# A change to a kernel

A Trainium2 kernel in raw Bass. Each change is traced through the code before it is run; then its result is given, and at the end why.

## The inputs

From the reference program:

~~~python
D_MODEL = 1024
BATCH = 1
SEQ = 256
DEPTH = 1
HG_HEADS = 4
HG_KDIM = 128
HG_VDIM = 128
HG_F = HG_HEADS * HG_KDIM
HG_V = HG_HEADS * HG_VDIM
HG_CHUNK = 64
MLA_HEADS = 8
MLA_NOPE = 64
MLA_ROPE = 32
MLA_VDIM = 64
MLA_QK = MLA_NOPE + MLA_ROPE
MLA_Q_RANK = 256
MLA_KV_RANK = 128
ATTN_BLOCK = 128
ROPE_THETA = 10000.0
N_GROUPS = 8
EXPERTS_PER_GROUP = 8
N_EXPERTS = N_GROUPS * EXPERTS_PER_GROUP
TOP_K = 2
D_EXPERT = 256
MOE_BLOCK = 128
PLE_DIM = 256
EPS = 1e-6
IN_WIDTHS = (HG_F, HG_F, HG_F, HG_V, HG_V, MLA_Q_RANK, MLA_KV_RANK, MLA_ROPE, D_MODEL, D_MODEL)
D_IN = HG_F * 3 + HG_V * 2 + MLA_Q_RANK + MLA_KV_RANK + MLA_ROPE + 2 * D_MODEL
GRID_W = 64
CTX_LEN = 256
CONV_W = 1024
CONV_K = 3
N_HEADS = 16
HEAD_DIM = 64
ATTN_W = N_HEADS * HEAD_DIM
WIN_ROWS_MAX = 8
WIN_COLS = 16
ROPE_BASE = 10000.0
N_BRANCH = 2
IN_SIZES = [CONV_W] * 4 + [ATTN_W] * 4 + [D_MODEL] * N_BRANCH
IN_COLS = sum(IN_SIZES)
K_OFF = 4 * CONV_W + ATTN_W
V_END = 4 * CONV_W + 3 * ATTN_W
def setup_inputs(seed=0):
    out = dict(first_inputs(seed))
    for name, value in second_inputs(seed + 1).items():
        if name != "x":
            out[name + "_2"] = value
    return out
def setup_inputs(seed=0):
    import zlib
    import numpy as np
    out = dict(_drawn_inputs(seed))
    spreads = {}
    factors = {'mla_qa_norm': 3.095,
     'mla_kva_norm': 3.132,
     'q_norm': 4.651,
     'k_norm': 4.314,
     'b_rg': 13.382,
     'b_re': 24.449,
     'conv_b_2': 8.0,
     'rpb_2': 31.596,
     'hg_lb': 3.985,
     'ln_ple': 4.85,
     'b_mod_2': 3.412,
     'post_g_2': 3.894}
    for name, (base, spread) in spreads.items():
        noise = np.random.default_rng([zlib.crc32(name.encode()), seed]).standard_normal(out[name].shape)
        drawn = base * np.exp(spread * noise) if base else spread * noise
        out[name] = __import__('jax').numpy.asarray(drawn.astype(out[name].dtype))
    for name, factor in factors.items():
        out[name] = (out[name] * factor).astype(out[name].dtype)
    return out
~~~

## The kernel

This version passes the check below. Parts that the changes do not touch are left out, as marked.

~~~python
from contextlib import ExitStack
import numpy as np
import concourse.bass as bass
from concourse import mybir
F32 = mybir.dt.float32
I32 = mybir.dt.int32
U8 = mybir.dt.uint8
ALU = mybir.AluOpType
ACT = mybir.ActivationFunctionType
AX_X = mybir.AxisListType.X
P = 128
T = 256
TT = T // P
D = 1024
DK = D // P
# ... lines 16 to 19 left out
QK = NOPE + ROPE
QR, KVR = 256, 128
NG, EPG = 8, 8
FE = 256
SLOT = 64
# ... lines 25 to 30 left out
TOEP = (2 * GW - 1) * ROWS
RING = 8
LEVELS = [128, 64, 32, 16, 8, "base_fwd", "base_bwd", "diag"]
GLA_BANKS = (0, 4, 6)
# ... lines 35 to 41 stand in the diff
CONST_COLS, _at = {}, 0
for _name, _n in (("ident", 128), ("ustrict", 128), ("ones", 256), ("rot", 128), ("cosT", 256), ("sinT", 256),
                  ("winmask", 256), ("flip", 128), ("invfreq", 16), ("iota_slot", 128), ("rev8", 8), ("pick2", 2), ("row0", 128), ("round_id", ROUNDS)):
    CONST_COLS[_name] = (_at, _n)
# ... lines 46 to 92 left out
def build(nc, a, out):
    with ExitStack() as ctx:
        sems = {}
        def S(name):
            if name not in sems:
                sems[name] = ctx.enter_context(nc.semaphore(name))
            return sems[name]
        def sb(name, shape, dt=F32):
            return ctx.enter_context(nc.sbuf_tensor(name, shape, dt))
        ring = sb("ring", [P, RING, 2048])
        X = sb("X", [P, TT, D])
        HN = sb("HN", [P, TT, D])
        HT = sb("HT", [P, DK, T])
# ... lines 106 to 112 left out
        RW = sb("RW", [P, DK, 72])
        LNM = sb("LNM", [P, DK])
# ... lines 115 to 119 left out
        def small(*shape):
            n = int(np.prod(shape))
            v = SM[:, sm_at[0]:sm_at[0] + n]
            sm_at[0] += n
            if len(shape) == 2:
                v = v.rearrange("p (a b) -> p a b", a=shape[0])
            if len(shape) == 3:
                v = v.rearrange("p (a b c) -> p a b c", a=shape[0], b=shape[1])
            return v
# ... lines 129 to 140 left out
        def const(name):
            at, n = CONST_COLS[name]
            return CST[:, at:at + n]
        def vec(name, k=0, n=1):
            at = VEC_ROWS[name][0] + k
            return VEC[:, at:at + n]
        def over(ap, *shape):
            return ap.to_broadcast([P] + list(shape))
        ident = const("ident")
# ... lines 150 to 154 left out
        GATE = area(7168, 16, T)
# ... lines 156 to 181 left out
        PTR = area(5632, 2, T)
# ... lines 183 to 186 left out
        SEL = area(E0, TT, P)
# ... lines 188 to 193 left out
        LGT = area(E0 + 3072, TT, 72)
# ... lines 195 to 220 left out
        ss = {n: small(2) for n in ("x", "hm", "ctx", "ple", "two", "y")}
        rs = {n: small(2) for n in ss}
        SSL, RSL = small(4), small(4)
        SS2, SSY = small(TT, 4), small(TT, 4)
        SSH, RSH = small(32), small(32)
        SSO, RSO = small(8), small(8)
        ANG, CS, SN = small(TT, 16), small(TT, 16), small(TT, 16)
# ... lines 228 to 233 stand in the diff
        DLT, E2W, DEN, W1, W2 = small(2), small(2), small(2), small(2), small(2)
        WT = small(TT, 8)
        WPR = small(EPG // 2)
        CNT, NR, ENDS, STA = small(8), small(8), small(8), small(8)
        RK, POS = small(TT, 8), small(2)
        TAB = small(ROUNDS, 8)
        TABR = small(ROUNDS)
        B = [ctx.enter_context(nc.psum_tensor(f"bank{i}", [P, 512], F32)) for i in range(8)]
        def wcols(w, c0, n, k=DK):
            return w[0].rearrange("(k p) n -> p k n", p=P)[:, :, c0:c0 + n], k, n
# ... lines 244 to 246 left out
        def fill(src, name, feature=True, ncols=256):
            fills.append(src)
            k, n = src[1], src[2]
            for c0 in range(0, n, ncols):
                results.append((name, len(fills) - 1, c0, feature, min(ncols, n - c0)))
        fill(wcols(w_in, COL_CQ, 256), name="cq", feature=False)
        fill(wcols(w_in, COL_CKV, 160), name="ckv", feature=False)
# ... lines 254 to 264 left out
        for c in range(8):
            fill(wcols(w_in, COL_GA + 256 * c, 256), name="gate")
        for c in range(4):
            fill(wcols(w_in2, C_K + 256 * c, 256), name="kc")
        for c in range(4):
            fill(wcols(w_in2, C_V + 256 * c, 256), name="vc", feature=False)
        for c in range(2):
# ... lines 272 to 281 stand in the diff
            fill(wcols(a["w_ple_gate"], 256 * c, 256), name="ple", feature=False)
        for name, col, feature in (("zb", C_ZB, True), ("ga", C_GA, True), ("gb", C_GB, True), ("za", C_ZA, True),
                                   ("b", C_B, True), ("c", C_C, True), ("xin", C_X, True), ("q2", C_Q, True),
                                   ("k2", C_K, True), ("v2", C_V, False)):
            for c in range(4):
                fill(wcols(w_in2, col + 256 * c, 256), name=name, feature=feature)
# ... lines 288 to 295 left out
        of = {}
# ... lines 297 to 303 left out
        emptied, _n = {}, {"dve": 0, "act": 0}
# ... lines 305 to 348 left out
        def c_slot(f):
            return (C_BASE + f - NA) % RING
        def slot_of(f):
            return f % RING if f < NA else c_slot(f)
# ... lines 353 to 359 stand in the diff
        def nth(tag, seq=NORMS):
            return seq.index(tag) + 1
        block = ctx.enter_context(nc.Block())
        @block.sync
        def _(sp):
            sp.dma_start(X[:], a["x"][0].rearrange("(t p) d -> p t d", p=P)).then_inc(S("x_in"), 16)
# ... lines 366 to 379 left out
            sp.wait_ge(S("early_in"), EARLY)
# ... lines 381 to 386 left out
            def expert_dma(j, g, extra=False):
# ... lines 388 to 390 left out
                if kind == "down":
                    src = a["w2"][0, bass.ds(g * EPG + e, 1), :, :].rearrange("o (c p) n -> p (o c) n", p=P)
                    sp.dma_start(dst.rearrange("p (c n) -> p c n", c=2), src).then_inc(arrived, 16)
                else:
# ... lines 395 to 401 stand in the diff
                    sp.wait_ge(S("res_a"), last_result[NA - MRING + j] + 1)
                expert_dma(j, 0, extra=j in EXTRA)
            for j in range(MRING + len(EXTRA), NM):
# ... lines 405 to 420 left out
            for t in range(TT):
                sp.wait_ge(S("final"), t + 1)
                sp.dma_start(out[0, t * P:t * P + P, :], HN[:, t, :]).then_inc(S("stored"), 16)
# ... lines 424 to 430 left out
        def _(pe):
# ... lines 432 to 435 left out
            def product(i, act, first=None, parts=(0, 1)):
                name, f, c0, feature, n = results[i]
                if first is None and 0 in parts:
                    wait_bank(i)
                if c0 == 0 and 0 in parts:
                    wait_slot(pe, f)
                w, bank = slot_view(f), bank_of(i)
                k_n = fills[f][1]
                for part in parts:
                    for k in range(k_n):
                        if feature:
                            mm = pe.matmul(bank[:, part * T:part * T + T], w[:, k, c0 + part * P:c0 + part * P + P],
                                           act[:, k, :], start=(k == 0), stop=(k == k_n - 1))
                        else:
                            mm = pe.matmul(bank[:, part * 256:part * 256 + n], act[:, k, part * P:part * P + P],
                                           w[:, k, c0:c0 + n], start=(k == 0), stop=(k == k_n - 1))
                if 1 in parts:
                    mm.then_inc(S(ready_sem(i)[0]), 1)
            def products(name, act):
                for i in of[name]:
                    product(i, act)
            def turn_rows(src, first_bank=4):
                for k in range(DK):
                    for t in range(TT):
                        mm = pe.transpose(B[first_bank + k // 2][:, (k % 2) * T + t * P:(k % 2) * T + t * P + P], src(k, t), ident)
                    if k % 2 == 1:
                        mm.then_inc(S("turned"), 1)
            def cols(tile):
                return lambda k, t: tile[:, t, k * P:k * P + P]
            pe.wait_ge(S("early_in"), EARLY)
            pe.wait_ge(S("early_in"), EARLY)
            pe.transpose(B[0][:, 0:NVEC], VROW[0:NVEC, :], ident[0:NVEC, 0:NVEC]).then_inc(S("vec_ps"), 1)
            pe.wait_ge(S("normed"), nth("x", NORMED))
# ... lines 469 to 553 left out
            for i in range(of["gate"][0] - 4, of["gate"][0]):
                pe.wait_ge(S("emptied_" + emptied[i][0]), emptied[i][1])
# ... lines 556 to 562 left out
            pe.wait_ge(S("normed"), nth("ctx", NORMED))
# ... lines 564 to 603 left out
            products("yb", OTM)
            pe.wait_ge(S("normed"), nth("o", NORMED))
            for c in range(GH):
                for t in range(TT):
                    mm = pe.transpose(B[6 + c // 2][:, (c % 2) * T + t * P:(c % 2) * T + t * P + P],
                                      OO[:, t, c, :], ident)
# ... lines 610 to 641 stand in the diff
                    if j in EXTRA:
                        pe.wait_ge(S("arr_extra"), 16 * len(EXTRA))
                    else:
                        pe.wait_ge(S(f"arr_m{n}"), slot_after[j])
# ... lines 646 to 649 left out
            def moe_round(r, first=False):
                def at(n, k):
                    return r * n + k
                pe.wait_ge(S("sel"), at(1, 1))
                if not first:
                    pe.wait_ge(S("moe_x"), r)
                for k in range(DK):
                    for t in range(TT):
                        mm = pe.matmul(B[0][:, k * SLOT:k * SLOT + SLOT], HN[:, t, k * P:k * P + P], SEL[:, t, 0:SLOT],
# ... lines 659 to 668 stand in the diff
                    if p >= 2:
                        pe.wait_ge(S("hid"), at(PAIRS, p - 1))
                    js = [moe_index[("up", 2 * p + e, 0)] for e in range(2)]
                    for j in js:
# ... lines 673 to 682 left out
                def turn_hidden(p):
                    pe.wait_ge(S("hid"), at(PAIRS, p + 1))
# ... lines 685 to 687 left out
                def down(p):
                    pe.wait_ge(S("hht"), at(PAIRS, p + 1))
                    for e in range(2):
# ... lines 691 to 693 left out
                        for c in range(2):
                            for half in range(2):
                                mm = pe.matmul(B[5][half * SLOT:half * SLOT + SLOT, :],
                                               HHT[:, p % 2, c, e * SLOT:e * SLOT + SLOT], w[:, c, half * 512:half * 512 + 512],
                                               start=(p == 0 and e == 0 and c == 0),
# ... lines 699 to 704 stand in the diff
                    turn_hidden(p)
                    down(p)
                pe.wait_ge(S("yy"), at(1, 1))
                for t in range(TT):
                    for half in range(2):
                        rows = slice(half * SLOT, half * SLOT + SLOT)
                        mm = pe.matmul(B[2 * t + half][:, :], STR[rows, t * P:t * P + P], YY[rows, :], start=True, stop=True)
                mm.then_inc(S("scat_ps"), 1)
            for i in range(NRA - 4, NRA):
                pe.wait_ge(S("emptied_" + emptied[i][0]), emptied[i][1])
            pe.wait_ge(S("normed"), nth("hm", NORMED))
# ... lines 716 to 726 left out
            pe.wait_ge(S("normed"), nth("two", NORMED))
# ... lines 728 to 731 left out
            def rotate(m):
                i = (of["q2"] + of["k2"])[m]
                pe.wait_ge(S("emptied_act"), emptied[i][1])
# ... lines 735 to 747 left out
            for i in of["v2"]:
                pe.wait_ge(S("emptied_" + emptied[i][0]), emptied[i][1])
            products("yconv", YA)
            for i in of["yconv"]:
                pe.wait_ge(S("emptied_" + emptied[i][0]), emptied[i][1])
# ... lines 753 to 794 left out
        def _(act):
            def sumsq(src, tag):
                for t in range(TT):
                    ins = nc.scalar.activation(HN[:, t, :], src[:, t, :], ACT.Square, accum_out=ss[tag][:, t:t + 1])
                ins.then_inc(S("sumsq"), 1)
            def turned(tag, done, gain):
                for k in range(4, 8):
                    if k % 2 == 0:
                        act.wait_ge(S("turned"), 4 * nth(tag, TURNS) - 3 + k // 2)
                    nc.scalar.activation(HT[:, k, :], B[4 + k // 2][:, (k % 2) * T:(k % 2) * T + T], ACT.Copy,
                                         scale=gain(k)).then_inc(S(done), 1)
            act.wait_ge(S("x_in"), 16)
            sumsq(X, "x")
            act.dma_start(QKN[:, 0, :], a["q_norm"][0].partition_broadcast(P)).then_inc(S("small_in"), 16)
            act.dma_start(QKN[:, 1, :], a["k_norm"][0].partition_broadcast(P)).then_inc(S("small_in"), 16)
            act.dma_start(ONB[:], a["hg_onorm"][0].partition_broadcast(P)).then_inc(S("small_in"), 16)
            act.dma_start(POSI[:], a["positions"].rearrange("o (t p) -> p (o t)", p=P),
                          allow_slow_non_contiguous=True).then_inc(S("small_in"), 16)
            act.dma_start(MSF, a["masks"].rearrange("p a b -> p (a b)"))\
# ... lines 814 to 821 stand in the diff
            act.wait_ge(S("vec"), 1)
            turned("x", "hT_act", lambda k: vec("ln_mix", k))
            act.dma_start(HN[:], a["ctx_2"][0].rearrange("(t p) d -> p t d", p=P)).then_inc(S("ctx_in"), 16)
            act.wait_ge(S("cc"), 1)
            nc.scalar.activation(CSG, CC[:, :, 0:2], ACT.Sigmoid).then_inc(S("sig_c"), 1)
            act.wait_ge(S("emptied_dve"), emptied[of["ckv"][0]][1])
# ... lines 828 to 831 left out
            ins.then_inc(S("sumsq"), 1)
# ... lines 833 to 845 left out
            ins.then_inc(S("sumsq"), 1)
            for n, i in enumerate(of["ukv"]):
                wait_result(act, i)
                nc.scalar.activation(KV[:, :, 256 * n:256 * n + 256], bank_of(i)[:, :].rearrange("p (t c) -> p t c", t=TT),
                                     ACT.Copy).then_inc(S("emptied_act"), 1)
            for i in range(of["q"][0], of["gate"][0]):
# ... lines 852 to 857 left out
                elif name == "v":
                    nc.scalar.activation(V[:, :, 256 * n:256 * n + 256], bank_of(i)[:, :].rearrange("p (t c) -> p t c", t=TT),
                                         ACT.Copy).then_inc(S("emptied_act"), 1)
# ... lines 861 to 863 left out
                else:
                    if n >= 2:
                        act.wait_ge(S("mod_sum"), n - 1)
                    nc.scalar.activation(MRW[:, n % 2, :], bank_of(i)[:, 0:256], ACT.Copy).then_inc(S("emptied_act"), 1)
                if i == of["mod"][3]:
                    act.wait_ge(S("sumsq"), nth("ctx"))
                    act.wait_ge(S("emptied_dve"), emptied[of["uq"][-1]][1])
                    nc.scalar.activation(SQ[:, 0], QKM[:, 0].rearrange("p t (h d) -> p (t h) d", h=MH), ACT.Square)
                    act.wait_ge(S("km"), 1)
                    nc.scalar.activation(SQ[:, 1], QKM[:, 1].rearrange("p t (h d) -> p (t h) d", h=MH), ACT.Square)\
                      .then_inc(S("sumsq"), 1)
            act.wait_ge(S("fgate"), 1)
            nc.scalar.activation(SF[:, :, :], SF[:, :, :], ACT.Ln).then_inc(S("logf"), 1)
            for h in range(0, MH, 2):
                act.wait_ge(S("qkT_ps"), h + 1)
                nc.scalar.activation(QKT[0:QK, h, :], B[4 + h % 4][0:QK, :], ACT.Copy).then_inc(S("qkT_even"), 1)
            scale = QK ** -0.5
# ... lines 881 to 885 left out
            def context_values(n):
                i = of["vc"][n]
                wait_result(act, i)
                nc.scalar.activation(VC[:, :, 256 * n:256 * n + 256], bank_of(i)[:, :].rearrange("p (t c) -> p t c", t=TT),
                                     ACT.Copy).then_inc(S("emptied_act"), 1)
# ... lines 891 to 920 left out
            act.wait_ge(S("emptied_act"), emptied[of["kc"][-1]][1])
            act.dma_start(KC.rearrange("p a t -> p (a t)"), HN[:].rearrange("p a t -> p (a t)")).then_inc(S("kc_in"), 16)
# ... lines 923 to 928 left out
            nc.scalar.activation(OSQ, OO.rearrange("p t h v -> p (t h) v"), ACT.Square).then_inc(S("sumsq"), 1)
            act.wait_ge(S("ogT_ps"), 1)
            for c in range(2):
                ins = nc.scalar.activation(OTG[:, 2 * c:2 * c + 2, :].rearrange("p a t -> p (a t)"), B[6 + c][:, :], ACT.Copy)
            ins.then_inc(S("ogT"), 1)
# ... lines 934 to 961 stand in the diff
                    nc.scalar.activation(SGM[:, p % 2], B[3 + p % 2][:, 0:FE], ACT.Sigmoid).then_inc(S("moe_sig"), 1)
                sigmoid(0)
                for p in range(PAIRS):
                    if p + 1 < PAIRS:
                        sigmoid(p + 1)
                    act.wait_ge(S("hht_ps"), at(PAIRS, p + 1))
                    nc.scalar.activation(HHT[:, p % 2].rearrange("p c s -> p (c s)"), B[6 + p % 2][:, 0:2 * P], ACT.Copy)\
                      .then_inc(S("hht"), 1)
                act.wait_ge(S("moe_used"), at(NM, NM))
                nc.scalar.activation(YY, B[5][:, :], ACT.Copy).then_inc(S("yy"), 1)
# ... lines 972 to 979 left out
            def square_two(n):
                act.wait_ge(S("ple_x"), n + 1)
                for t in range(TT):
                    ins = nc.scalar.activation(HN[:, t, 256 * n:256 * n + 256], X[:, t, 256 * n:256 * n + 256], ACT.Square,
                                               accum_out=SS2[:, t, n:n + 1])
                return ins
            act.wait_ge(S("sumsq"), nth("ple"))
            for n, i in enumerate(of["ple"]):
# ... lines 988 to 990 left out
                if n == 0:
                    act.wait_ge(S("rms"), nth("ple"))
                for t in range(TT):
                    ins = nc.scalar.activation(SG[:, n % 2, t, :], bank_of(i)[:, t * 256:t * 256 + 256], ACT.Sigmoid,
                                               scale=rs["ple"][:, t:t + 1])
# ... lines 996 to 998 left out
            square_two(3).then_inc(S("sumsq"), 1)
# ... lines 1000 to 1012 left out
            for n, i in enumerate(of["c"]):
                wait_result(act, i)
                nc.scalar.activation(UC[:, 2 * n:2 * n + 2, 1:T + 1], bank_of(i)[:, :].rearrange("p (a t) -> p a t", a=2),
                                     ACT.Copy).then_inc(S("emptied_act"), 1)
            for m, i in enumerate(of["q2"] + of["k2"]):
# ... lines 1018 to 1020 left out
                nc.scalar.activation(RAW[:, m % 2, :], bank_of(i)[:, :], ACT.Copy).then_inc(S("emptied_act"), 1)
            act.wait_ge(S("conv"), 8)
            for n, i in enumerate(of["v2"]):
                wait_result(act, i)
                nc.scalar.activation(V2[:, :, 256 * n:256 * n + 256], bank_of(i)[:, :].rearrange("p (t c) -> p t c", t=TT),
                                     ACT.Copy).then_inc(S("emptied_act"), 1)
            act.wait_ge(S("roped"), 8)
            def exp2(n):
# ... lines 1029 to 1031 left out
                nc.scalar.activation(PR2[:, n % 3, :], B[2 + n % 3][:, :], ACT.Exp, bias=NMX2[:, n % 2:n % 2 + 1],
                                     accum_out=SUM2[:, n % 2:n % 2 + 1]).then_inc(S("na_p"), 1)
# ... lines 1034 to 1043 left out
            for n, i in enumerate(of["wo"]):
                act.wait_ge(S("emptied_dve"), emptied[i][1])
                for t in range(TT):
                    ins = nc.scalar.activation(HN[:, t, 256 * n:256 * n + 256], bank_of(i)[:, t * 256:t * 256 + 256], ACT.Square,
                                               accum_out=SSY[:, t, n:n + 1])
# ... lines 1049 to 1162 left out
        def _(dve):
            V_ = nc.vector
            links = [0]
            def link(ins):
                links[0] += 1
                ins.then_inc(S("dve_chain"), 1)
                dve.wait_ge(S("dve_chain"), links[0])
# ... lines 1170 to 1181 left out
            def turned(tag, done, gain, ks=range(4), bias=None, first_bank=4):
                for k in ks:
                    if k % 2 == 0:
                        dve.wait_ge(S("turned"), 4 * nth(tag, TURNS) - 3 + k // 2)
                    src = B[first_bank + k // 2][:, (k % 2) * T:(k % 2) * T + T]
                    if bias is None:
                        V_.tensor_scalar(HT[:, k, :], src, gain(k), None, ALU.mult).then_inc(S(done), 1)
                    else:
                        V_.tensor_scalar(HT[:, k, :], src, gain(k), bias(k), ALU.mult, ALU.add).then_inc(S(done), 1)
# ... lines 1191 to 1194 left out
            V_.tensor_copy(VEC[:], B[0][:, 0:NVEC]).then_inc(S("vec"), 1)
            dve.wait_ge(S("vec"), 1)
            at = VEC_ROWS["hg_lb"][0]
# ... lines 1198 to 1228 left out
            V_.tensor_copy(CQ[:, :, :], tiles(i)).then_inc(S("emptied_dve"), 1)
            i = of["ckv"][0]
            wait_result(dve, i)
            V_.tensor_copy(CK[:, :, :], tiles(i)[:, :, 0:160]).then_inc(S("emptied_dve"), 1)
# ... lines 1233 to 1250 left out
                V_.tensor_scalar(CQT[:, c, :], B[4][:, c * T:c * T + T], vec("mla_qa_norm", c), None, ALU.mult)
            V_.tensor_scalar(CKT, B[5][:, 0:T], vec("mla_kva_norm"), None, ALU.mult).then_inc(S("latT"), 1)
            for n, i in enumerate(of["uq"]):
                wait_result(dve, i)
                V_.tensor_copy(QKM[:, 0, :, 256 * n:256 * n + 256], tiles(i)).then_inc(S("emptied_dve"), 1)
# ... lines 1256 to 1297 left out
            scale = QK ** -0.5
# ... lines 1299 to 1317 left out
                V_.tensor_tensor_scan(FC[:, h, :], const("ones"), SF[:, h, :], 0.0, ALU.mult, ALU.add)
                ins = V_.tensor_tensor_scan(BX[:, h, 1:T], const("ones")[:, 0:T - 1], SF[:, GH + h, 0:T - 1], 0.0,
                                            ALU.mult, ALU.add)
# ... lines 1321 to 1366 left out
            dve.wait_ge(S("sumsq"), nth("o"))
            link(V_.tensor_reduce(SSO, OSQ, AX_X, ALU.add))
            V_.tensor_scalar(SSO, SSO, 1.0 / GK, EPS, ALU.mult, ALU.add).then_inc(S("mean_sq"), 1)
            dve.wait_ge(S("rms"), nth("o"))
            dve.wait_ge(S("small_in"), SMALL)
# ... lines 1372 to 1378 left out
            dve.wait_ge(S("emptied_act"), emptied[of["gate"][-1]][1])
            for n, i in enumerate(of["yb"]):
                wait_result(dve, i)
                V_.tensor_tensor(pair(8, n), pair(8, n), bank_of(i)[:, :], ALU.mult).then_inc(S("emptied_dve"), 1)
            for n, i in enumerate(of["ya"]):
                wait_result(dve, i)
# ... lines 1385 to 1402 stand in the diff
            rev = over(const("rev8").unsqueeze(1), TT, 8)
            def first_max(v, mx, onehot):
                link(V_.tensor_reduce(mx, v, AX_X, ALU.max))
                link(V_.tensor_tensor(VAL, v, over(mx.unsqueeze(2), TT, 8), ALU.is_equal))
                link(V_.tensor_tensor(VAL, VAL, rev, ALU.mult))
                link(V_.tensor_reduce(VMX, VAL, AX_X, ALU.max))
                return V_.tensor_tensor(onehot, VAL, over(VMX.unsqueeze(2), TT, 8), ALU.is_equal)
            first_max(g, GMX, GOH).then_inc(S("group"), 1)
            V_.tensor_tensor(GEXP, g, over(GMX.unsqueeze(2), TT, 8), ALU.subtract).then_inc(S("gdiff"), 1)
            dve.wait_ge(S("group"), 1)
            for t in range(TT):
# ... lines 1414 to 1419 stand in the diff
            V_.tensor_tensor(DLT, M2, M1, ALU.subtract).then_inc(S("ediff"), 1)
            dve.wait_ge(S("gexp"), 1)
            link(V_.tensor_reduce(GSM, GEXP, AX_X, ALU.add))
            link(V_.reciprocal(PGR, GSM))
            dve.wait_ge(S("eexp"), 1)
            link(V_.tensor_scalar(DEN, E2W, 1.0, None, ALU.add))
            link(V_.reciprocal(W1, DEN))
            link(V_.tensor_tensor(W1, W1, PGR, ALU.mult))
# ... lines 1428 to 1447 stand in the diff
            link(V_.tensor_scalar(TABR, TABR, float(NG - 1), None, ALU.min))
            V_.tensor_copy(RT[:, 1:1 + ROUNDS], TABR)
# ... lines 1450 to 1459 stand in the diff
                dve.wait_ge(S("sel"), at(1, 1))
                V_.tensor_scalar(POS, POS, float(SLOT), None, ALU.subtract).then_inc(S("pos_next"), 1)
                dve.wait_ge(S("gath_ps"), at(1, 1))
                V_.tensor_tensor(XG, B[0][:, :].rearrange("p (k s) -> p k s", k=DK), over(LNM[:].unsqueeze(2), DK, SLOT),
                                 ALU.mult).then_inc(S("gath"), 1)
                dve.wait_ge(S("sel_ps"), at(1, 1))
# ... lines 1466 to 1469 left out
                dve.wait_ge(S("wpr"), at(1, 1))
                for p in range(PAIRS):
                    bank = B[3 + p % 2]
                    dve.wait_ge(S("moe_sig"), at(PAIRS, p + 1))
                    V_.tensor_tensor(SGM[:, p % 2], SGM[:, p % 2], bank[:, 0:FE], ALU.mult).then_inc(S("moe_silu"), 1)
                    dve.wait_ge(S("moe_silu"), at(PAIRS, p + 1))
                    V_.scalar_tensor_tensor(out=HHR[:, p % 2], in0=bank[:, FE:2 * FE], scalar=WPR[:, p:p + 1],
                                            in1=SGM[:, p % 2], op0=ALU.mult, op1=ALU.mult).then_inc(S("hid"), 1)
                    if p == 0:
                        dve.wait_ge(S("str"), at(1, 1))
                        dve.wait_ge(S("pos_next"), at(1, 1))
                        select()
                dve.wait_ge(S("scat_ps"), at(1, 1))
                for t in range(TT):
                    for half in range(2):
                        xs = X[:, t, half * 512:half * 512 + 512]
# ... lines 1486 to 1492 stand in the diff
                moe_round(r)
            mean_sq("ple", D)
            turned("ple", "pleT_dve", lambda k: vec("ln_ple", k))
            for n, i in enumerate(of["ple"]):
                dve.wait_ge(S("emptied_act"), emptied[i][1])
# ... lines 1498 to 1500 left out
            dve.wait_ge(S("sumsq"), nth("two"))
# ... lines 1502 to 1512 left out
            for n, i in enumerate(of["b"]):
                wait_result(dve, i)
                dve.wait_ge(S("emptied_dve"), emptied[of["za"][n]][1])
                V_.tensor_tensor(two(YA, n), two(YA, n), bank_of(i)[:, :], ALU.mult).then_inc(S("emptied_dve"), 1)
            for n, i in enumerate(of["xin"]):
                wait_result(dve, i)
                dve.wait_ge(S("emptied_act"), emptied[of["c"][n]][1])
                u = UC[:, 2 * n:2 * n + 2, 1:T + 1]
                V_.tensor_tensor(u, u, bank_of(i)[:, :].rearrange("p (a t) -> p a t", a=2), ALU.mult)\
                  .then_inc(S("emptied_dve"), 1)
            dve.wait_ge(S("emptied_dve"), emptied[of["xin"][-1]][1])
# ... lines 1524 to 1548 left out
            for n, i in enumerate(of["yconv"]):
                wait_result(dve, i)
                V_.tensor_tensor(two(GA, n), two(GA, n), bank_of(i)[:, :], ALU.mult).then_inc(S("emptied_dve"), 1)
# ... lines 1552 to 1556 left out
            def na_out(c):
                dve.wait_ge(S("na_pv"), c + 1)
                V_.tensor_tensor(HT[:, c, :], B[c % 2][:, 0:T], ZB[:, c, :], ALU.mult).then_inc(S("na_o"), 1)
# ... lines 1560 to 1573 left out
                V_.tensor_tensor(two(GB, n), two(GB, n), bank_of(i)[:, :], ALU.mult).then_inc(S("emptied_dve"), 1)
# ... lines 1575 to 1612 left out
~~~

## The check

Each version is built for the chip and then run in the instruction-level simulator with its race detector on. The run must end, and the outputs must be finite and agree with the reference within bounds. A version can fail by a data race, a semaphore race, a deadlock, NaN or inf, wrong values, a read of memory that it has not written, or a refusal by the build. The simulator fills memory that was never written with NaN and refuses most reads of bytes that still belong to an earlier tile.

## Change 1, to the kernel above

~~~diff
--- before.py
+++ after.py
@@ -35,7 +35,7 @@
 MASK_OF = {32: 0, 16: 1, 8: 2, "base_fwd": 3, "base_bwd": 4, "diag": 5}
 VEC_ROWS, _at = {}, 0
 for _name, _n in (("pre_g_2", 8), ("b_mod_2", 16), ("conv_w_2", 24), ("conv_b_2", 8), ("c_2", 8), ("c_ctx_2", 8),
-                  ("ln_mix", 8), ("ln_ple", 8), ("mla_qa_norm", 2), ("mla_kva_norm", 1), ("hg_lb", 16)):
+                  ("ln_mix", 8), ("ln_ple", 8), ("ln_moe", 8), ("mla_qa_norm", 2), ("mla_kva_norm", 1), ("hg_lb", 16)):
     VEC_ROWS[_name] = (_at, _n)
     _at += _n
 NVEC = _at
@@ -228,6 +228,7 @@
         POSF, KQ, RED = small(2), small(TT, 16), small(TT, 16)
         MX, NMX, SUM, RSM = small(2, 2), small(2, 2), small(2, 2), small(2, 2)
         MX2, NMX2, SUM2, RSM2 = small(2), small(2), small(2), small(2)
+        SSM, GCNT = small(TT, 4), small(TT, 8)
         GMX, GEXP, GSM, PGR = small(2), small(TT, 8), small(2), small(2)
         VAL, VMX, GOH = small(TT, 8), small(2), small(TT, 8)
         EL, EL2, M1, M2, O1, O2 = small(TT, 8), small(TT, 8), small(2), small(2), small(TT, 8), small(TT, 8)
@@ -272,10 +273,11 @@
             fill(wcols(a["w_oB"], 512 * c, 512, 4), name="yb")
         for c in range(2):
             fill(wcols(a["w_oA"], 512 * c, 512, 4), name="ya")
+        fill(wcols(a["w_ple_proj"], 0, 256, 2), name="pp", feature=False)
         for c in range(4):
             fill(wcols(a["w_out"], 256 * c, 256), name="out", feature=False)
-        for c in range(2):
-            fill(wcols(a["w_ple_proj"], 512 * c, 512, 2), name="pp", feature=False)
+        for c in range(1, 4):
+            fill(wcols(a["w_ple_proj"], 256 * c, 256, 2), name="pp", feature=False)
         NA = len(fills)
         NRA = len(results)
         for c in range(4):
@@ -353,7 +355,7 @@
         def slot_view(f):
             _, k, n = fills[f]
             return ring[:, slot_of(f), 0:k * n].rearrange("p (k n) -> p k n", k=k)
-        EARLY, SMALL = 16 * 12, 16 * 11
+        EARLY, SMALL = 16 * 13, 16 * 11
         NORMS = ["x", "lat", "ctx", "qk", "o", "hm", "ple", "two", "y"]
         NORMED = [n for n in NORMS if n not in ("ple", "y")]
         TURNS = ["x", "ctx", "hm", "ple", "two"]
@@ -395,7 +397,7 @@
                     name = ("w1", "w3")[half]
                     src = a[name][0, bass.ds(g * EPG + e, 1), :, :].rearrange("o (p k) n -> p (o k) n", p=P)
                     sp.dma_start(dst.rearrange("p (k n) -> p k n", k=DK), src).then_inc(arrived, 16)
-            for j in (4, 5, 6, 0, 1, 2, 3, 7, 8, 9, 10, 12, 13, 11):
+            for j in (4, 0, 1, 2, 3, 5, 12, 13, 6, 7, 8, 9, 10, 11):
                 if j in EXTRA or j < MRING - RING:
                     sp.wait_ge(S("merged"), 4)
                 else:
@@ -610,32 +612,54 @@
             mm.then_inc(S("ogT_ps"), 1)
             pe.wait_ge(S("ogT"), 1)
             products("ya", OTG)
-            pe.wait_ge(S("merged"), 4)
-            products("out", GATE[:, 0:8, :])
-            pe.wait_ge(S("emptied_dve"), emptied[of["out"][-1]][1])
-            turn_rows(lambda k, t: X[:, t, :].rearrange("p (q k) -> p k q", k=DK)[:, k, :])
-            pe.wait_ge(S("rT_dve"), 4)
-            pe.wait_ge(S("rT_act"), 4)
-            pe.wait_ge(S("small_in"), SMALL)
-            for t in range(TT):
-                for k in range(DK):
-                    mm = pe.matmul(B[4][:, t * 72:t * 72 + 72], HT[:, k, t * P:t * P + P], RW[:, k, :],
-                                   start=(k == 0), stop=(k == DK - 1))
-            mm.then_inc(S("logits_ps"), 1)
             pe.wait_ge(S("p_in"), 16)
             for c in range(2):
                 for t in range(TT):
                     mm = pe.transpose(B[6][:, c * T + t * P:c * T + t * P + P], PRAW[:, t, c * P:c * P + P], ident)
             mm.then_inc(S("pT_ps"), 1)
+            pe.wait_ge(S("pT"), 1)
+            product(of["pp"][0], PTR)
+            pe.wait_ge(S("merged"), 4)
+            def turn_router(n):
+                pe.wait_ge(S("emptied_dve"), emptied[of["out"][n]][1])
+                if n >= 2:
+                    pe.wait_ge(S("rT_dve"), n - 1)
+                    pe.wait_ge(S("rT_act"), n - 1)
+                for k in (2 * n, 2 * n + 1):
+                    for t in range(TT):
+                        mm = pe.transpose(B[4 + n % 2][:, (k % 2) * T + t * P:(k % 2) * T + t * P + P],
+                                          X[:, t, k * P:k * P + P], ident)
+                mm.then_inc(S("turned"), 1)
+            def logits(n):
+                if n == 0:
+                    pe.wait_ge(S("small_in"), SMALL)
+                pe.wait_ge(S("rT_dve"), 5 if n == 3 else n + 1)
+                pe.wait_ge(S("rT_act"), min(n + 1, 3))
+                for k in (2 * n, 2 * n + 1):
+                    for t in range(TT):
+                        mm = pe.matmul(B[6 + t][:, 0:72], HT[:, k, t * P:t * P + P], RW[:, k, :],
+                                       start=(k == 0), stop=(k == DK - 1))
+                return mm
+            outs = [lambda n=n: product(of["out"][n], GATE[:, 0:8, :]) for n in range(4)]
+            outs[0]()
+            outs[1]()
+            turn_router(0)
+            outs[2]()
+            turn_router(1)
+            logits(0)
+            turn_router(2)
+            logits(1)
+            logits(2)
+            outs[3]()
+            turn_router(3)
+            logits(3).then_inc(S("logits_ps"), 1)
+            product(of["pp"][1], PTR)
             pe.wait_ge(S("group"), 1)
-            U, ONE = const("ustrict"), const("ones")[:, 0:P]
-            pe.matmul(B[5][:, 0:8], U, GOH[:, 0, :], start=True, stop=True)
-            pe.matmul(B[5][:, 8:16], ONE, GOH[:, 0, :], start=True, stop=False)
-            pe.matmul(B[5][:, 8:16], U, GOH[:, 1, :], start=False, stop=True)
-            pe.matmul(B[5][:, 16:24], ONE, GOH[:, 0, :], start=True, stop=False)
-            pe.matmul(B[5][:, 16:24], ONE, GOH[:, 1, :], start=False, stop=True).then_inc(S("rank_ps"), 1)
-            pe.wait_ge(S("pT"), 1)
-            products("pp", PTR)
+            gates = GOH.rearrange("p t g -> p (t g)")
+            pe.matmul(B[4][:, 0:16], const("ustrict"), gates, start=True, stop=True)
+            pe.matmul(B[4][:, 16:32], const("ones")[:, 0:P], gates, start=True, stop=True).then_inc(S("rank_ps"), 1)
+            product(of["pp"][2], PTR)
+            product(of["pp"][3], PTR)
             def slot_in(j, r):
                 n = moe_slot(j)
                 if isinstance(r, int):
@@ -659,10 +683,8 @@
                                        start=(t == 0), stop=(t == TT - 1))
                 mm.then_inc(S("gath_ps"), 1)
                 for t in range(TT):
-                    mm = pe.matmul(B[1][:, 0:EPG], SEL[:, t, :], WT[:, t, :], start=(t == 0), stop=(t == TT - 1))
-                for t in range(TT):
                     mm = pe.transpose(B[2][:, t * P:t * P + P], SEL[:, t, :], ident)
-                mm.then_inc(S("sel_ps"), 1)
+                mm.then_inc(S("str_ps"), 1)
                 pe.wait_ge(S("gath"), at(1, 1))
                 def up(p):
                     bank = B[3 + p % 2]
@@ -699,6 +721,11 @@
                                                stop=(p == PAIRS - 1 and e == 1 and c == 1))
                         mm.then_inc(S("moe_used"), 1)
                 up(0)
+                if first:
+                    pe.wait_ge(S("weighted"), 1)
+                for t in range(TT):
+                    mm = pe.matmul(B[1][:, 0:EPG], SEL[:, t, :], WT[:, t, :], start=(t == 0), stop=(t == TT - 1))
+                mm.then_inc(S("sel_ps"), 1)
                 for p in range(PAIRS):
                     if p + 1 < PAIRS:
                         up(p + 1)
@@ -814,8 +841,8 @@
                .then_inc(S("masks_in"), 16)
             act.dma_start(RB[:, 0:8], a["b_rg"][0].partition_broadcast(P)).then_inc(S("small_in"), 16)
             act.dma_start(RB[:, 8:72], a["b_re"][0].partition_broadcast(P)).then_inc(S("small_in"), 16)
-            act.dma_start(RW[:, :, 0:8], a["w_rg"][0].rearrange("(p k) n -> p k n", p=P)).then_inc(S("small_in"), 16)
-            act.dma_start(RW[:, :, 8:72], a["w_re"][0].rearrange("(p k) n -> p k n", p=P)).then_inc(S("small_in"), 16)
+            act.dma_start(RW[:, :, 0:8], a["w_rg"][0].rearrange("(k p) n -> p k n", p=P)).then_inc(S("small_in"), 16)
+            act.dma_start(RW[:, :, 8:72], a["w_re"][0].rearrange("(k p) n -> p k n", p=P)).then_inc(S("small_in"), 16)
             act.dma_start(LNM[:], a["ln_moe"][0].rearrange("(p k) -> p k", p=P)).then_inc(S("small_in"), 16)
             act.dma_start(PG[:], a["post_g_2"][0].partition_broadcast(P)).then_inc(S("small_in"), 16)
             act.dma_start(BGT[:], a["b_mod_2"][0, 2048:3072].partition_broadcast(P)).then_inc(S("small_in"), 16)
@@ -934,28 +961,42 @@
             act.wait_ge(S("normed"), nth("o", NORMED))
             act.dma_start(PRAW[:], a["p"][0, 0].rearrange("(t p) d -> p t d", p=P)).then_inc(S("p_in"), 16)
             act.wait_ge(S("kc_in"), 16)
-            act.wait_ge(S("emptied_dve"), emptied[of["out"][-1]][1])
-            sumsq(X, "hm")
-            act.wait_ge(S("small_in"), SMALL)
-            turned("hm", "rT_act", lambda k: LNM[:, k:k + 1])
             act.wait_ge(S("pT_ps"), 1)
             nc.scalar.activation(PTR.rearrange("p a t -> p (a t)"), B[6][:, :], ACT.Copy).then_inc(S("pT"), 1)
+            def square_out(n):
+                act.wait_ge(S("emptied_dve"), emptied[of["out"][n]][1])
+                for t in range(TT):
+                    ins = nc.scalar.activation(HN[:, t, 256 * n:256 * n + 256], X[:, t, 256 * n:256 * n + 256], ACT.Square,
+                                               accum_out=SSM[:, t, n:n + 1])
+                return ins
+            def router_column(n):
+                k = 2 * n + 1
+                act.wait_ge(S("turned"), 4 * nth("hm", TURNS) - 3 + n)
+                nc.scalar.activation(HT[:, k, :], B[4 + n % 2][:, T:2 * T], ACT.Copy, scale=vec("ln_moe", k))\
+                  .then_inc(S("rT_act"), 1)
             def embedding(n):
                 i = of["pp"][n]
                 wait_result(act, i)
                 nc.scalar.activation(PP[:, :, 256 * n:256 * n + 256], bank_of(i)[:, :].rearrange("p (t c) -> p t c", t=TT),
                                      ACT.Copy).then_inc(S("emptied_act"), 1)
+            embedding(0)
+            square_out(0)
+            square_out(1)
+            router_column(0)
+            square_out(2)
+            router_column(1)
+            router_column(2)
+            square_out(3).then_inc(S("sumsq"), 1)
             act.wait_ge(S("gdiff"), 1)
             nc.scalar.activation(GEXP, GEXP, ACT.Exp).then_inc(S("gexp"), 1)
-            embedding(0)
+            for n in range(1, 4):
+                embedding(n)
             act.wait_ge(S("ediff"), 1)
             nc.scalar.activation(E2W, DLT, ACT.Exp).then_inc(S("eexp"), 1)
-            for n in range(1, 4):
-                embedding(n)
             def moe_round(r):
                 def at(n, k):
                     return r * n + k
-                act.wait_ge(S("sel_ps"), at(1, 1))
+                act.wait_ge(S("str_ps"), at(1, 1))
                 nc.scalar.activation(STR, B[2][:, 0:T], ACT.Copy).then_inc(S("str"), 1)
                 def sigmoid(p):
                     act.wait_ge(S("moe_used"), at(NM, moe_index[("up", 2 * p + 1, 1)] + 1))
@@ -1385,18 +1426,32 @@
                 V_.tensor_tensor(pair(0, n), pair(0, n), bank_of(i)[:, :], ALU.mult).then_inc(S("emptied_dve"), 1)
                 dve.wait_ge(S("emptied_dve"), emptied[i][1])
                 V_.tensor_tensor(pair(0, n), pair(0, n), pair(8, n), ALU.add).then_inc(S("merged"), 1)
-            for n, i in enumerate(of["out"]):
+            def add_out(n):
+                i = of["out"][n]
                 wait_result(dve, i)
                 xs = X[:, :, 256 * n:256 * n + 256]
                 V_.tensor_tensor(xs, xs, tiles(i), ALU.add).then_inc(S("emptied_dve"), 1)
+            def router_column(k):
+                dve.wait_ge(S("turned"), 4 * nth("hm", TURNS) - 3 + k // 2)
+                V_.tensor_scalar(HT[:, k, :], B[4 + k // 2 % 2][:, (k % 2) * T:(k % 2) * T + T], vec("ln_moe", k), None, ALU.mult)\
+                  .then_inc(S("rT_dve"), 1)
+            add_out(0)
+            add_out(1)
+            router_column(0)
+            add_out(2)
+            router_column(2)
+            router_column(4)
+            add_out(3)
+            router_column(6)
+            router_column(7)
+            dve.wait_ge(S("sumsq"), nth("hm"))
+            link(V_.tensor_reduce(ss["hm"], SSM, AX_X, ALU.add))
             mean_sq("hm", D)
-            dve.wait_ge(S("small_in"), SMALL)
-            turned("hm", "rT_dve", lambda k: LNM[:, k:k + 1])
             dve.wait_ge(S("logits_ps"), 1)
             dve.wait_ge(S("small_in"), SMALL)
             dve.wait_ge(S("rms"), nth("hm"))
             for t in range(TT):
-                ins = V_.scalar_tensor_tensor(out=LGT[:, t, :], in0=B[4][:, 72 * t:72 * t + 72], scalar=rs["hm"][:, t:t + 1],
+                ins = V_.scalar_tensor_tensor(out=LGT[:, t, :], in0=B[6 + t][:, 0:72], scalar=rs["hm"][:, t:t + 1],
                                               in1=RB[:], op0=ALU.mult, op1=ALU.add)
             link(ins)
             g = LGT[:, :, 0:8]
@@ -1414,6 +1469,26 @@
                 link(V_.tensor_tensor(GEX, LGT[:, t, 8:72].rearrange("p (g e) -> p g e", g=NG),
                                       over(GOH[:, t, :].unsqueeze(2), NG, EPG), ALU.mult))
                 link(V_.tensor_reduce(EL[:, t, :], GEX.rearrange("p g e -> p e g"), AX_X, ALU.add))
+            def select():
+                for t in range(TT):
+                    ins = V_.tensor_scalar(SEL[:, t, :], const("iota_slot"), POS[:, t:t + 1], None, ALU.is_equal)
+                ins.then_inc(S("sel"), 1)
+            dve.wait_ge(S("rank_ps"), 1)
+            link(V_.tensor_copy(GCNT, B[4][:, 16:32].rearrange("p (t g) -> p t g", t=TT)))
+            V_.tensor_copy(RK[:, 0, :], B[4][:, 0:8])
+            V_.tensor_tensor(RK[:, 1, :], B[4][:, 8:16], GCNT[:, 0, :], ALU.add)
+            link(V_.tensor_tensor(CNT, GCNT[:, 0, :], GCNT[:, 1, :], ALU.add))
+            link(V_.tensor_scalar(NR, CNT, 0.5, None, ALU.is_gt))
+            for lot in range(1, T // SLOT):
+                link(V_.scalar_tensor_tensor(out=NR, in0=CNT, scalar=SLOT * lot + 0.5, in1=NR, op0=ALU.is_gt, op1=ALU.add))
+            link(V_.tensor_scalar(NR[:, 0:1], NR[:, 0:1], 1.0, None, ALU.max))
+            link(V_.tensor_tensor_scan(ENDS, const("ones")[:, 0:8], NR, 0.0, ALU.mult, ALU.add))
+            link(V_.tensor_tensor(STA, ENDS, NR, ALU.subtract))
+            link(V_.scalar_tensor_tensor(out=RK, in0=over(STA.unsqueeze(1), TT, 8), scalar=float(SLOT), in1=RK,
+                                         op0=ALU.mult, op1=ALU.add))
+            link(V_.tensor_tensor(RK, RK, GOH, ALU.mult))
+            link(V_.tensor_reduce(POS, RK, AX_X, ALU.add))
+            select()
             link(first_max(EL, M1, O1))
             link(V_.scalar_tensor_tensor(out=EL2, in0=O1, scalar=-1e30, in1=EL, op0=ALU.mult, op1=ALU.add))
             link(first_max(EL2, M2, O2))
@@ -1428,20 +1503,7 @@
             link(V_.tensor_tensor(W2, W1, E2W, ALU.mult))
             link(V_.tensor_tensor(O1, O1, over(W1.unsqueeze(2), TT, 8), ALU.mult))
             link(V_.tensor_tensor(O2, O2, over(W2.unsqueeze(2), TT, 8), ALU.mult))
-            V_.tensor_tensor(WT, O1, O2, ALU.add)
-            dve.wait_ge(S("rank_ps"), 1)
-            V_.tensor_copy(RK, B[5][:, 0:16].rearrange("p (t g) -> p t g", t=TT))
-            link(V_.tensor_copy(CNT, B[5][:, 16:24]))
-            link(V_.tensor_scalar(NR, CNT, 0.5, None, ALU.is_gt))
-            for lot in range(1, T // SLOT):
-                link(V_.scalar_tensor_tensor(out=NR, in0=CNT, scalar=SLOT * lot + 0.5, in1=NR, op0=ALU.is_gt, op1=ALU.add))
-            link(V_.tensor_scalar(NR[:, 0:1], NR[:, 0:1], 1.0, None, ALU.max))
-            link(V_.tensor_tensor_scan(ENDS, const("ones")[:, 0:8], NR, 0.0, ALU.mult, ALU.add))
-            link(V_.tensor_tensor(STA, ENDS, NR, ALU.subtract))
-            link(V_.scalar_tensor_tensor(out=RK, in0=over(STA.unsqueeze(1), TT, 8), scalar=float(SLOT), in1=RK,
-                                         op0=ALU.mult, op1=ALU.add))
-            link(V_.tensor_tensor(RK, RK, GOH, ALU.mult))
-            link(V_.tensor_reduce(POS, RK, AX_X, ALU.add))
+            V_.tensor_tensor(WT, O1, O2, ALU.add).then_inc(S("weighted"), 1)
             link(V_.tensor_tensor(TAB, over(ENDS.unsqueeze(1), ROUNDS, 8), over(const("round_id").unsqueeze(2), ROUNDS, 8),
                                   ALU.is_le))
             link(V_.tensor_reduce(TABR, TAB, AX_X, ALU.add))
@@ -1450,10 +1512,6 @@
             V_.tensor_scalar(RT[:, 14:15], ENDS[:, 7:8], float(NM), float(-RING), ALU.mult, ALU.add)
             V_.tensor_copy(RT[:, 0:1], ENDS[:, 7:8]).then_inc(S("table"), 1)
             dve.wait_ge(S("table"), 1)
-            def select():
-                for t in range(TT):
-                    ins = V_.tensor_scalar(SEL[:, t, :], const("iota_slot"), POS[:, t:t + 1], None, ALU.is_equal)
-                ins.then_inc(S("sel"), 1)
             def moe_round(r):
                 def at(n, k):
                     return r * n + k
@@ -1486,7 +1544,6 @@
                         ins = V_.tensor_tensor(xs, xs, B[2 * t + half][:, :], ALU.add)
                 ins.then_inc(S("moe_x"), 1)
                 dve.wait_ge(S("moe_x"), at(1, 1))
-            select()
             moe_round(0)
             rounds = dve.value_load(RT[0:1, 0:1], min_val=4, max_val=ROUNDS)
             with dve.Fori(1, rounds) as r:
~~~

### Trace

1. Hunks in order.
 - `VEC_ROWS` gains `ln_moe` (8 rows). `SSM` and `GCNT` are added to `SM`, 8 + 16 floats.
 - `pp` becomes four 256-column fills, the first one before `out`.
 - `EARLY` goes from 12 to 13 DMAs. The expert load order changes.
 - PE: `pT` and pp0 come early. The router transposes go to banks 4/5 by pairs, the logits to banks 6/7, the rank to bank 4. `sel_ps` is split into `str_ps` and `sel_ps`, with `weighted` added.
 - `RW` is loaded as (k p).
 - ACT: squares per slice into `SSM`, odd router columns, and embedding(0) early.
 - DVE: `add_out` and even router columns, `select` moved early, and the weights after it.

2. Vector rows. 8+16+24+8+8+8+8+8+2+1+16 = 107, and the new total is 115, within the 128 partitions of `VROW[0:NVEC, :]`. The loads are left out. There are 11 names before and 12 after, so a rise of one DMA suits `EARLY`. ACT has `act.wait_ge(S("vec"), 1)` before any use, and DVE waits on the same semaphore.

3. Is the channel order still consistent? The router transpose reads `X[:, t, k * P:k * P + P]`, so row p is channel 128k+p. `RW` is "(k p)" and the gain is `vec("ln_moe", k)`, so all three agree. The expert path keeps `LNM` "(p k)" and w1 "(p k)". The writer of HN is left out and untouched.

4. Fill order and the ring. The tail was ya0 ya1 out0-3 pp0 pp1. It is now ya0 ya1 pp0 out0-3 pp1 pp2 pp3, so the last eight are pp0, out0-3, pp1-3. If MRING is 12, which `j < MRING - RING` and the old order suggest, then j=4 waits on pp0, j=5 on out0, and so on to j=11 on pp3. The new tuple has j=4 first, then 0-3 on `merged`, then 5, 12, 13, 6 to 11. Each wait is for something that PE reaches without any expert data. No cycle appears.

5. Result order. PE issues pp0, out0, out1, out2, out3, pp1, pp2, pp3, the order of `results`, so `res_a` counts match. The number of results is still 8. With four rotating banks, out3 waits for pp0 to be emptied, which is `embedding(0)`, placed before `square_out(0)` on ACT. pp1 waits for out0, pp2 for out1 and pp3 for out2. DVE empties `out` in order and ACT empties `pp` in order.

6. Router chain by hand. Before hm, `turned` is 8, and the wait is 4*3-3+n = 9+n.
 - n=0: PE after emptied out0; DVE column 0 gives rT_dve 1, ACT column 1 gives rT_act 1.
 - n=1: column 2 gives 2 and column 3 gives 2.
 - n=2: PE waits rT >= 1 on both before rewriting bank 4. Columns 4 and 5 give 3 and 3.
 - logits(2) needs 3 and 3. DVE runs `router_column(4)` before `add_out(3)`, so it does not need out3.
 - n=3: PE waits rT >= 2 for bank 5. DVE does 6 and 7, giving 5; logits(3) waits 5 and min(4,3) = 3.

 Every value is reached, and no engine waits on something behind its own wait.

7. Accumulation bits. Logits for t use `B[6 + t][:, 0:72]`, one group per bank, started at k=0. The transposes between them go to banks 4 and 5 and the products to 0-3, so no start clears an open group. Bank 6 held the transposed `PRAW`, and PE waited on `pT`. Bank 7 was read for `ogT`, waited on by PE.

8. Do ACT and DVE touch one PSUM bank together? After `turned` for n=0, DVE reads `B[4][:, 0:256]` and ACT reads `B[4][:, T:2 * T]`. The same happens for n=1 on bank 5 and n=2 on bank 4. Nothing orders the two reads. The Trainium skill's PSUM page states that two engines in one bank and quadrant at once collide, reads against reads included. The old code split by bank: DVE had 4/5 and ACT 6/7. No bytes conflict in the ordinary sense, since both are reads. The printed text does not show whether the detector counts read against read. This stays open as the main risk.

9. Squares and sum. ACT waits for `kc_in`, then for emptied out[n], and writes slice n of HN. The last square increments `sumsq` once. DVE waits `nth("hm")`, reduces `SSM` to `ss["hm"]` through a link, then `mean_sq`. All eight entries of `SSM` are written.

10. Rank. `gates` is (t g), 16 columns. Columns 0:16 of bank 4 are strict ranks, 16:32 the totals. RK0 = U·G0, and RK1 = U·G1 + GCNT0, equal to the old ONE·G0 + U·G1. CNT is the sum of both. Each DVE instruction takes at most one PSUM input. Bank 4's router reads are finished, since logits(2) waited on 3 and 3. `GCNT` is linked before its readers.

11. Does PE and ACT order hold around `group`? DVE signals group, then gdiff. PE runs pp1, rank, pp2, pp3. ACT does gexp, embeddings 1-3, then ediff. DVE waits rank_ps before it issues ediff. Embeddings 1-3 need only PE, so this flows.

12. MoE round. `sel_ps` now follows `up(0)`. SEL is rewritten by `select()` at p == 0, after DVE's `sel_ps` wait, so the later matmul has read it. `weighted` covers WT in round 0. ACT waits `str_ps` r+1, incremented once per round. Bank 1 is rewritten only by the scatter, after `yy`. Round 0's banks 0-3 are covered by the `NRA - 4` to `NRA` emptied waits. `select` runs once before round 0, and the old call is removed.

13. Earlier writes. PTR is written after `pT_ps`, hence after the ya matmuls. PP's first slice is written before `out` has read GATE. The placement of PP, and the sizes of `SM` and E0, are left out, so an overlap cannot be established from the printed lines.

14. Weighing. Counts, channel order and accumulation groups close. The open points are the unordered same-bank reads of step 8 and the unseen placement of PP. No certain fault was found. The riskiest new access is bank 4's rewrite in `turn_router(2)`, closed by `pe.wait_ge(S("rT_dve"), n - 1)` and its `rT_act` twin. The forecast is a pass, with a bank conflict as the alternative.

Verdict before the run: it passes the check (chance of passing: 62 in 100).

### Result

The version failed with a data race.

~~~text
PsumBankConflict: PSUM bank conflict (core 0): Activation READ(bank4) and the earlier DVE READ(bank4) both use PSUM bank 4, partitions 0-31, and nothing orders them: the earlier instruction is DVE instruction #190 and engine Activation is only synchronized with DVE instructions through #189.
Prior Instruction I-4844 : DVE TensorScalarPtr wait:S[turned]>=9 out=[dt.float32@HT_set:[[2048, 128], [1, 256]]] in=[dt.float32@bank4_set:[[512, 128], [1, 256]], dt.float32@VEC_set+88:[[115, 128], [1, 1]]] op0=AluOpType.mult reverse0=False op1=AluOpType.bypass reverse1=False apply_transpose=False is_tensor_scalar_addr=False is_scalar_tensor_tensor=False is_tensor_tensor_scan=False negate_second_output=False  update:S[rT_dve]++1
Current Instruction I-3887 : ACT Activation wait:S[turned]>=9 out=[dt.float32@HT_set+256:[[2048, 128], [1, 256]]] in=[dt.float32@bank4_set+256:[[512, 128], [1, 256]], 0, dt.float32@VEC_set+89:[[115, 128], [1, 1]], 0] func=ActivationFunctionType.Copy  update:S[rT_act]++1
~~~

## Trying a fix

Step 8 found this. The earlier read, DVE instruction #190, is `router_column(0)` on `bank4` with `rT_dve`; the current one is ACT's `router_column` at `bank4_set+256`. Both wait only for `turned` >= 9. ACT is synchronized through #189, so it lacks a wait for the DVE column of the same pair, at n = 0, 1 and 2.

~~~diff
--- before.py
+++ after.py
@@ -973,4 +973,5 @@
                 k = 2 * n + 1
                 act.wait_ge(S("turned"), 4 * nth("hm", TURNS) - 3 + n)
+                act.wait_ge(S("rT_dve"), n + 1)
                 nc.scalar.activation(HT[:, k, :], B[4 + n % 2][:, T:2 * T], ACT.Copy, scale=vec("ln_moe", k))\
                   .then_inc(S("rT_act"), 1)
~~~

DVE columns 0, 2 and 4 raise `rT_dve` to 1, 2 and 3, so each ACT read now follows its bank partner. No cycle arises: DVE needs no ACT column of the same pair, and PE already waits for both engines before it reuses bank 4 or 5. Columns 6 and 7 are both DVE reads. The left-out placement of `PP`, and faults hidden behind this early stop, remain the main risk. Chance of passing: 75 in 100.

The patched version passed the check.

The run confirms that one wait in ACT's `router_column` clears the conflict at all three pairs, and that the new wait makes no deadlock. The patched version was not run on a chip. The patch cures the fault and keeps the rest of the change. It gives up the overlap of the two reads of a pair. It puts no new hold on ACT's later squares: `square_out(2)` and `square_out(3)` already wait for `add_out(2)` and `add_out(3)`, which DVE issues after `router_column(0)` and `router_column(4)`. The left-out placement of `PP`, which the forecast called a risk, caused no failure.

## Why change 1 failed

The columns are disjoint, but the rule is by bank and 32-partition quadrant. The Trainium skill's PSUM page states it, reads against reads included. Before the change the bank split met it: DVE's `turned` read banks 4 and 5, and ACT's read banks 6 and 7.

The rule is not the simulator's alone: for a chip, the page reports `PSUM_COLLISION`, status 1004 and wrong data for ScalarE and VectorE reads that overlap in time.

The trace in hindsight. Step 8 found the exact pair, the banks and the missing order, and cited the right page. It then left the finding open because the printed text does not show "whether the detector counts read against read". Step 14 let that doubt outweigh a stated hardware rule and wrote "No certain fault was found".

Step 8's "No bytes conflict in the ordinary sense" is true and beside the point. Step 14's choice of the bank 4 rewrite in `turn_router(2)` as riskiest was misplaced: its two waits do protect PE's write. Step 6 counted the semaphores rightly, but its waits order PE against each reader, not ACT's read against DVE's read of the same pair. The patched version adds that order.

To carry over. When a change splits one PSUM bank's columns between ScalarE and VectorE, look for something that orders their accesses against each other: a wait of one on the other, or a chain of waits through a third engine. A shared wait on the PE write does not order them, and two unordered reads of disjoint columns in one bank and quadrant still conflict.
